# A change to a kernel

A Trainium2 kernel in raw Bass. Each change is traced through the code before it is run; then its result is given, and at the end why.

## The inputs

From the reference program:

~~~python
D_MODEL = 1024
BATCH = 1
SEQ = 512
DEPTH = 1
RET_HEADS = 4
RET_QK_DIM = 128
RET_V_DIM = 256
MLSTM_HEADS = 4
MLSTM_QK_DIM = 128
MLSTM_V_DIM = 256
CONV_WIDTH = 4
CHUNK = 128
ROPE_BASE = 10000.0
N_GROUPS = 4
EXPERTS_PER_GROUP = 8
N_EXPERTS = N_GROUPS * EXPERTS_PER_GROUP
TOP_K = 2
D_EXPERT = 512
MOE_BLOCK = 128
NORM_EPS = 1e-6
RET_QK = RET_HEADS * RET_QK_DIM
RET_V = RET_HEADS * RET_V_DIM
M_QK = MLSTM_HEADS * MLSTM_QK_DIM
M_V = MLSTM_HEADS * MLSTM_V_DIM
IN_SPLITS = (RET_QK, RET_QK, RET_V, RET_V, M_QK, M_QK, M_V, M_V, MLSTM_HEADS, MLSTM_HEADS, D_MODEL, D_MODEL)
D_IN = RET_QK * 2 + RET_V * 2 + M_QK * 2 + M_V * 2 + MLSTM_HEADS * 2 + D_MODEL * 2
kernel_name = "hybrid_retention_mlstm_hmoe"
_drawn_inputs = setup_inputs
def setup_inputs(seed: int = 0) -> dict:
    key = jax.random.key(seed)
    ks = jax.random.split(key, 24)
    L, D = DEPTH, D_MODEL
    def nrm(k, shape, scale):
        return jax.random.normal(k, shape, jnp.float32) * scale
    return {
        "x": nrm(ks[0], (BATCH, SEQ, D), 1.0),
        "norm_mix_w": 1.0 + nrm(ks[1], (L, D), 0.02),
        "w_in": nrm(ks[2], (L, D, D_IN), D ** -0.5),
        "ret_gn_w": 1.0 + nrm(ks[3], (L, RET_V), 0.02),
        "w_ret_branch": nrm(ks[4], (L, RET_V, D), RET_V ** -0.5),
        "mlstm_conv_w": nrm(ks[5], (L, CONV_WIDTH, 1, 2 * M_QK), CONV_WIDTH ** -0.5),
        "mlstm_conv_b": nrm(ks[6], (L, 2 * M_QK), 0.01),
        "b_igate": nrm(ks[7], (L, MLSTM_HEADS), 0.1),
        "b_fgate": jnp.linspace(3.0, 6.0, MLSTM_HEADS, dtype=jnp.float32)[None, :] + nrm(ks[8], (L, MLSTM_HEADS), 0.1),
        "mlstm_gn_w": 1.0 + nrm(ks[9], (L, M_V), 0.02),
        "w_mlstm_branch": nrm(ks[10], (L, M_V, D), M_V ** -0.5),
        "w_out": nrm(ks[11], (L, D, D), D ** -0.5),
        "norm_ffn_w": 1.0 + nrm(ks[12], (L, D), 0.02),
        "w_group": nrm(ks[13], (L, D, N_GROUPS), D ** -0.5),
        "b_group": nrm(ks[14], (L, N_GROUPS), 0.01),
        "w_expert_router": nrm(ks[15], (L, D, N_EXPERTS), D ** -0.5),
        "b_expert_router": nrm(ks[16], (L, N_EXPERTS), 0.01),
        "w_gate": nrm(ks[17], (L, N_EXPERTS, D, D_EXPERT), D ** -0.5),
        "w_up": nrm(ks[18], (L, N_EXPERTS, D, D_EXPERT), D ** -0.5),
        "w_down": nrm(ks[19], (L, N_EXPERTS, D_EXPERT, D), D_EXPERT ** -0.5),
        "norm_final_w": 1.0 + nrm(ks[20], (D,), 0.02),
    }
def setup_inputs(seed=0):
    import zlib
    import numpy as np
    out = dict(_drawn_inputs(seed))
    spreads = {}
    factors = {'ret_gn_w': 16.858,
     'mlstm_conv_b': 4.263,
     'b_igate': 64.0,
     'mlstm_gn_w': 10.724,
     'b_group': 16.979,
     'b_expert_router': 14.912,
     'norm_final_w': 8.726,
     'norm_ffn_w': 5.019}
    for name, (base, spread) in spreads.items():
        noise = np.random.default_rng([zlib.crc32(name.encode()), seed]).standard_normal(out[name].shape)
        drawn = base * np.exp(spread * noise) if base else spread * noise
        out[name] = jnp.asarray(drawn.astype(out[name].dtype))
    for name, factor in factors.items():
        out[name] = (out[name] * factor).astype(out[name].dtype)
    return out
~~~

## The kernel

This version passes the check below. Parts that the changes do not touch are left out, as marked.

~~~python
import concourse.bass as bass
from concourse import mybir
from contextlib import ExitStack
F32 = mybir.dt.float32
F32R = mybir.dt.float32r
F16 = mybir.dt.float16
I32 = mybir.dt.int32
ALU = mybir.AluOpType
ACT = mybir.ActivationFunctionType
AX = mybir.AxisListType
P = 128
T = 512
D = 1024
TT = T // P
KD = D // P
H = 4
DK = 128
DV = 256
DA = DV + 1
NE, NG, EG = 32, 4, 8
FE = 512
KF = FE // P
CAP = 64
ROUNDS = T // CAP
EPS = 1e-6
BIG = 1e30
NO_TOKEN = 1024
KB = 1024
C_RQ, C_RK, C_RV, C_RG = 0, 512, 1024, 2048
C_MQ, C_MK, C_MV, C_MO = 3072, 3584, 4096, 5120
C_IF, C_GR, C_GM = 6144, 6152, 7176
B_RQ, B_RK, B_MQ, B_MK, B_RV, B_MV, B_RG, B_GR, B_GM, B_MO, B_WR, B_WM, B_WO = 0, 1, 2, 3, 4, 6, 8, 10, 12, 14, 16, 18, 20
BLOCKS = 22
IN_COLS = [C_RQ, C_RK, C_MQ, C_MK, C_RV, C_RV + 512, C_MV, C_MV + 512, C_RG, C_RG + 512,
           C_GR, C_GR + 512, C_GM, C_GM + 512, C_MO, C_MO + 512]
CHANNEL_MAJOR = {B_MQ, B_MK, B_GR, B_GR + 1, B_GM, B_GM + 1, B_WR, B_WR + 1, B_WM, B_WM + 1}
RING = 4
FAST = (B_MV, B_GR, B_RG, B_GM, B_MO)
F0 = B_MV
U_11, U_21, U_T1, U_22, U_T2, U_T3, U_T4 = range(7)
PRODUCTS = 7
FAST_ENTRIES = 2 * PRODUCTS * len(FAST)
FAST_HALVES = FAST_ENTRIES
ENTRIES = 4 * (BLOCKS - 2 * len(FAST)) + FAST_ENTRIES
# ... lines 45 to 51 stand in the diff
DECAY_EXPS = (10, 11, 12, 13)
QUERIES = (12, 13, 15, 20)
HALF = P // 2
LEAD = RING - 1
WAKE = 22
MIX_RAW = 3
MOE_RAW = 22
PAIRS = NE // 2
PAIR_CHUNKS = 12
R_CHUNKS = PAIR_CHUNKS * PAIRS
GUEST = 4
K_KDEC = 0
K_TOK = K_KDEC + H
K_LIMIT = K_TOK + TT
K_IDENT = 16
K_RMASK = K_IDENT + P
K_NOTYET = K_RMASK + H * P
K_BEFORE = K_NOTYET + P
K_QDEC = K_BEFORE + P
K_COS = K_QDEC + H * P
K_SIN = K_COS + TT * 64
K_SLOT = K_SIN + TT * 64
K_PRIO = K_SLOT + CAP
K_SELH = K_PRIO + NE
K_END = K_SELH + H * P
K_ROW = K_END
K_ALL = K_ROW + T
GAMMA = [1.0 - 2.0 ** (-5.0 - h) for h in range(H)]
def hybrid_block(nc, x, norm_mix_w, w_in, ret_gn_w, w_ret, conv_w, conv_b, b_i, b_f, mlstm_gn_w, w_mlstm, w_out,
                 norm_ffn_w, w_group, b_group, w_router, b_router, w_gate, w_up, w_down, norm_final_w, consts, out):
    ctx = ExitStack()
    with ctx:
        base = -(-nc.sbuf_base // 64) * 64
        def at(name, kib, shape, dt=F32):
            return nc.alloc_sbuf_tensor_at(name, shape, dt, offset=base + int(kib * KB))
        def sem(name):
            return ctx.enter_context(nc.semaphore(name))
        TOP = 206.8125
        hTh = at("hTh", 0, [P, KD, T], F32R)
        hTl = at("hTl", 16, [P, KD, T], F32R)
        mixTh = at("mixTh", 0, [P, KD, T], F32R)
        mixTl = at("mixTl", 16, [P, KD, T], F32R)
        rqn = at("rqn", 32, [P, TT, 512])
        rqT = at("rqT", 40, [P, H, T])
        rkT = at("rkT", 48, [P, H, T])
        rkn = at("rkn", 56, [P, TT, 512])
        dT = at("dT", 48, [P, H, T])
        Cst = at("Cst", 40, [P, H, DA])
        retTh = at("retTh", 32, [P, KD, T], F32R)
        retTl = at("retTl", 48, [P, KD, T], F32R)
        mrgTh = at("mrgTh", 32, [P, KD, T], F32R)
        mrgTl = at("mrgTl", 48, [P, KD, T], F32R)
        rvo = at("rvo", 64, [P, TT, D])
        msg = at("msg", 40, [P, 4, 512])
        convx = [at(f"convx{s}", k, [P, 4, 3 + T]) for s, k in enumerate((80, 128))]
        rtmp = at("rtmp", 88.25, [P, 2, 512])
        Rst = at("Rst", 88.25, [P, H, DV])
        csg = at("csg", 92.25, [P, T])
        selh = at("selh", 92.25, [H, H * P])
        rsg = [at(f"rsg{s}", k, [P, 512]) for s, k in enumerate((194 + K_QDEC * 4 / KB, 194 + K_COS * 4 / KB, 194 + K_RMASK * 4 / KB, 44.0625))]
        first21 = at("first21", TOP, [P, 4, 256], F32R)
        first21f = at("first21f", TOP + 4, [P, 4, 256])
        first21l = at("first21l", TOP + 4, [P, 4, 256], F32R)
        second = at("second", TOP + 8, [P, 4, 256], F32R)
        secondf = at("secondf", TOP + 12, [P, 4, 256])
        secondl = at("secondl", TOP + 12, [P, 4, 256], F32R)
        fourth = at("fourth", 32, [P, 4, 256], F32R)
        fourthf = at("fourthf", 36, [P, 4, 256])
        fourthl = at("fourthl", 36, [P, 4, 256], F32R)
        thirdf = at("thirdf", 194 + K_QDEC * 4 / KB, [P, 4, 256])
        mrg = at("mrg", 80, [P, KD, T])
        raw_moe = [at(f"raw_moe{s}", k, [P, 4, 512]) for s, k in
                   enumerate([64, 72, 0, 8, 16, 24, 80, 88, 144.0625, 152.0625, 104, 120, TOP, TOP + 8, 32, 40, 48, 56, 96, 112, 194.5625, 186.0625])]
        wh = at("wh", 96, [P, RING, 2, 512], F32R)
        wl = at("wl", 112, [P, RING, 2, 512], F32R)
        xt = at("xt", 128, [P, TT, D])
        mva = at("mva", 128, [P, TT, H, DA])
        x2 = at("x2", 128, [P, TT, D])
        raw_mix = [at(f"raw_mix{s}", k, [P, 4, 512]) for s, k in enumerate((144.0625, 152.0625, 160.0625, 56))]
        raw_first = at("raw_first", 80, [P, 4, 512])
# ... lines 132 to 200 left out
        rsq = small("rsq", [P, DV])
# ... lines 202 to 231 left out
        conv_a, conv_v, conv_s, mqk_ok, wq_ok = (sem(n) for n in (
# ... lines 233 to 339 left out
        def home(p, i, j, s):
            if FAST[p] in (B_GR, B_GM):
                return gate_home(mrg if FAST[p] == B_GR else sgm, i, j, s)
            if FAST[p] == B_MV:
                return mva[:, 2 * i + s, 2 * j:2 * j + 2, 0:DV]
# ... lines 345 to 502 left out
        def _(pe):
# ... lines 504 to 554 left out
            def ret_products(i):
                c, h = ret_step(i)
                cs, hv = slice(c * P, (c + 1) * P), slice(h * DV, (h + 1) * DV)
                pe.wait_ge(r_st, i + 1)
                m = nc.tensor.matmul(cb[:, i % 2, P:P + DV], st[:, i % 2, :], rvo[:, c, hv], start=True, stop=c == 0)
                if i >= 2:
                    pe.wait_ge(r_R, states_by(i - 2))
                if c > 0:
                    m = nc.tensor.matmul(cb[:, i % 2, P:P + DV], rqT[:, h, cs], Rst[:, h, :], start=False, stop=True)
                if c < TT - 1:
                    m = nc.tensor.matmul(cb[:, 2 + i % 2, 0:DV], rkn[:, c, h * P:(h + 1) * P], rvo[:, c, hv], start=True, stop=True)
                m.then_inc(r_o, 1)
            def ml_scores(i):
                c, h = divmod(i, 4)
                cs = slice(c * P, (c + 1) * P)
                if i == 0:
                    pe.wait_ge(r_out, 16)
                    pe.wait_ge(r_R, 12)
                    pe.wait_ge(mqk_ok, 8)
# ... lines 574 to 580 left out
            def ml_products(c, h):
                i, cs = 4 * c + h, slice(c * P, (c + 1) * P)
                pe.wait_ge(m_st, i + 1)
                m = nc.tensor.matmul(cb[:, i % 2, P:P + DA], st[:, i % 2, :], mva[:, c, h, :], start=True, stop=c == 0)
                if c > 0:
                    pe.wait_ge(m_C, i - 3)
                    pe.wait_ge(wq_ok, H)
                    m = nc.tensor.matmul(cb[:, i % 2, P:P + DA], gbc[:, h, cs], Cst[:, h, :], start=False, stop=True)
                if c < TT - 1:
                    pe.wait_ge(m_wk, i + 1)
                    m = nc.tensor.matmul(cb[:, 2 + i % 2, P:P + DA], wk[:, i % 2, :], mva[:, c, h, :], start=True, stop=True)
                m.then_inc(m_o, 1)
            def turn_out(n):
# ... lines 594 to 601 left out
                for t in range(TT):
                    m = turn(cb[:, n % 4, t * P:(t + 1) * P],
                             rvo[:, t, k * P:(k + 1) * P] if n < KD else mva[:, t, k // 2, (k % 2) * P:(k % 2 + 1) * P])
# ... lines 605 to 933 left out
        def _(act):
# ... lines 935 to 987 left out
            def ret_output(i):
# ... lines 989 to 992 left out
                nc.scalar.activation(rsq[:, :], cb[:, i % 2, P:P + DV], ACT.Square, accum_out=ssq[:, 4 * c + h:4 * c + h + 1])
                nc.scalar.activation(rvo[:, c, h * DV:(h + 1) * DV], cb[:, i % 2, P:P + DV], ACT.Copy).then_inc(r_out, 1)
            def ml_output(i):
                c, h = divmod(i, 4)
                act.wait_ge(m_rc, i + 1)
                nc.scalar.activation(mva[:, c, h, 0:DV], cb[:, i % 2, P:P + DV], ACT.Copy, scale=rden[:, i % 2:i % 2 + 1]).then_inc(m_h, 1)
# ... lines 999 to 1012 left out
            def ml_squares(n):
                h, t = (2, 0)[n // TT], n % TT
                act.wait_ge(mo_v, ((4, 4, 6, 6), (2, 2, 8, 8))[n // TT][t])
                for a in range(2):
                    m = nc.scalar.activation(rsq[:, :], mva[:, t, h + a, 0:DV], ACT.Square, accum_out=ssq[:, 4 * (h + a) + t:4 * (h + a) + t + 1])
# ... lines 1018 to 1049 left out
            def block_of(b):
# ... lines 1051 to 1054 left out
                for j in range(4):
# ... lines 1056 to 1069 left out
                    if b in (B_MQ + 1, B_MK + 1):
# ... lines 1071 to 1077 left out
                        if n < 4:
                            nc.scalar.activation(dst[:, j, :], dst[:, j, :], ACT.Silu).then_inc(mqk_ok, 1)
                        else:
                            act.wait_ge(mqk_ok, n)
# ... lines 1082 to 1245 left out
        def _(dve):
# ... lines 1247 to 1303 left out
            def ret_state(i):
# ... lines 1305 to 1308 left out
                if c == 0:
                    V.tensor_copy(Rst[:, h, :], cb[:, 2 + i % 2, 0:DV]).then_inc(r_R, 1)
                else:
                    V.scalar_tensor_tensor(Rst[:, h, :], Rst[:, h, :], GAMMA[h] ** P, cb[:, 2 + i % 2, 0:DV], ALU.mult, ALU.add).then_inc(r_R, 1)
# ... lines 1313 to 1316 left out
            def ml_state(i):
# ... lines 1318 to 1321 left out
                den, tmp = cb[:, i % 2, P + DV:P + DA], rden[:, i % 2:i % 2 + 1]
# ... lines 1323 to 1325 left out
                if c == 0:
                    V.tensor_copy(Cst[:, h, :], cb[:, 2 + i % 2, P:P + DA]).then_inc(m_C, 1)
                elif c < TT - 1:
                    V.scalar_tensor_tensor(Cst[:, h, :], Cst[:, h, :], gex[:, 2, i:i + 1], cb[:, 2 + i % 2, P:P + DA], ALU.mult, ALU.add).then_inc(m_C, 1)
# ... lines 1330 to 1387 left out
            def ret_gated(k):
# ... lines 1389 to 1395 left out
                for a in range(2):
                    hv, n = rvo[:, t, (2 * j + a) * DV:(2 * j + a + 1) * DV], 4 * t + 2 * j + a
                    m = V.scalar_tensor_tensor(hv, hv, rret[:, n:n + 1], home(p, i, j, s)[:, a * DV:(a + 1) * DV], ALU.mult, ALU.mult)
# ... lines 1399 to 1427 left out
            def ml_normed(half, n):
                dve.wait_ge(sq_ok, TT * (n + 2))
                rstd(3 + n, ssq[:, 8 * half:8 * half + 8], 8, DV)
                for t in range(TT):
                    for a in range(2):
                        hv = mva[:, t, 2 * half + a, 0:DV]
                        m = V.tensor_scalar(hv, hv, stat[:, 2, 4 * a + t:4 * a + t + 1], None, ALU.mult)
                m.then_inc(hm_ok, 1)
            def block_of(b):
# ... lines 1437 to 1451 left out
                for j in range(4):
# ... lines 1453 to 1475 left out
                    if b in (B_MQ + 1, B_MK + 1):
# ... lines 1477 to 1484 left out
                        if n >= 4:
                            dve.wait_ge(conv_s, n - 3)
                            V.scalar_tensor_tensor(dst, dst, DK ** -0.5, csg[:, :], ALU.mult, ALU.mult).then_inc(mqk_ok, 1)
# ... lines 1488 to 1505 left out
            def queries(j):
                if j == 0:
                    dve.wait_ge(mqk_ok, 8)
# ... lines 1509 to 1524 left out
            def ml_gated(i, j, s):
# ... lines 1526 to 1529 left out
                hv = mva[:, 2 * i + s, 2 * j:2 * j + 2, 0:DV]
                V.tensor_tensor(hv, hv, home(len(FAST) - 1, i, j, s).rearrange("p (h v) -> p h v", h=2), ALU.mult).then_inc(mo_v, 1)
            def fast_half(p, u, s):
# ... lines 1533 to 1556 left out
                if x == 11:
                    dve.wait_ge(r_out, 16)
                    variance(ssq[:, :], 16, DV)
# ... lines 1560 to 1573 left out
                if x - 2 * PRODUCTS * FAST.index(B_RG) in GATINGS:
                    ret_gated(GATINGS.index(x - 2 * PRODUCTS * FAST.index(B_RG)))
# ... lines 1576 to 1727 left out
            tables(0)
            dve.wait_ge(br_in, 144)
            most = dve.value_load(cnt[0:1, 0:1], min_val=0, max_val=T)
            with dve.Fori(1, ROUNDS, 1) as r:
                with dve.If(most > r * CAP):
                    all_pairs(r - 1)
                    add(r * PAIRS - 1, range(8))
                    tables(r)
            extra = dve.value_load(cnt[0:1, 1:2], min_val=0, max_val=ROUNDS - 1)
            all_pairs(extra)
            for g in range(4):
                t, c = divmod(g, 2)
                dve.wait_ge(fc_ps, g + 1)
                part = x2[:, t, c * 512:(c + 1) * 512]
                V.tensor_tensor(part, part, final_banks(t)[:, c, :], ALU.add).then_inc(fadd, 1)
            def scaled(t, src, cols):
                V.scalar_tensor_tensor(x2[:, t, cols], src, stat[:, 2, t:t + 1], wfin[:, cols], ALU.mult, ALU.mult).then_inc(fin_ok, 1)
            dve.wait_ge(sq_ok, 4 * TT + 1)
            variance(ssq[:, 0:1], 1, D)
            inverse_root(6, 1)
            dve.wait_ge(sq_ok, 4 * TT + 2)
            variance(ssq[:, 1:2], 1, D, 1)
            dve.wait_ge(wf_in, 16)
            scaled(0, x2[:, 0, :], slice(0, D))
            inverse_root(7, 1, 1)
            dve.wait_ge(sq_ok, 4 * TT + 4)
            variance(ssq[:, 2:4], 2, D, 2)
            scaled(1, x2[:, 1, :], slice(0, D))
            inverse_root(8, 2, 2)
            scaled(2, final_banks(2).rearrange("p c n -> p (c n)"), slice(0, D))
            for c in range(2):
                scaled(3, final_banks(3)[:, c, :], slice(512 * c, 512 * (c + 1)))
        @block.gpsimd
        def _(pool):
            pool.memset(onesq[:, :], 1.0).then_inc(zero_ok, 1)
            pool.wait_ge(hTl_ok, 2 * KD)
            pool.memset(wgh[:, :, :].bitcast(F32), 0.0).then_inc(zero_ok, 1)
            pool.memset(convx[0][:, :, 0:3], 0.0)
            pool.memset(convx[1][:, :, 0:3], 0.0).then_inc(zero_ok, 1)
            chain = [0]
            def own(ins):
                chain[0] += 1
                ins.then_inc(p_own, 1)
                pool.wait_ge(p_own, chain[0])
            def rotate(t, src, done):
                if done:
                    pool.wait_ge(rope_ok, done)
                xx = src[:, t, :].rearrange("p (h a d) -> p h a d", h=H, a=2)
                cos = kc[:, K_COS + 64 * t:K_COS + 64 * (t + 1)].unsqueeze(1)
                sin = kc[:, K_SIN + 64 * t:K_SIN + 64 * (t + 1)].unsqueeze(1).to_broadcast([P, H, 64])
                a_ = rtmp[:, 0, :].rearrange("p (h a d) -> p h a d", h=H, a=2)
                b_ = rtmp[:, 1, :].rearrange("p (h a d) -> p h a d", h=H, a=2)
                nc.gpsimd.tensor_tensor(rtmp[:, 0, :].rearrange("p (g d) -> p g d", d=64), src[:, t, :].rearrange("p (g d) -> p g d", d=64),
                                cos.to_broadcast([P, 2 * H, 64]), ALU.mult)
                nc.gpsimd.tensor_tensor(b_[:, :, 0, :], xx[:, :, 1, :], sin, ALU.mult)
                own(nc.gpsimd.tensor_tensor(b_[:, :, 1, :], xx[:, :, 0, :], sin, ALU.mult))
                nc.gpsimd.tensor_tensor(xx[:, :, 0, :], a_[:, :, 0, :], b_[:, :, 0, :], ALU.subtract)
                last = nc.gpsimd.tensor_tensor(xx[:, :, 1, :], a_[:, :, 1, :], b_[:, :, 1, :], ALU.add)
                return last
            pool.wait_ge(c_in, 48)
            for t in range(TT):
                pool.wait_ge(free[t], B_RQ + 1)
                rotate(t, rqn, t).then_inc(rope_ok, 1)
            for t in range(TT):
                pool.wait_ge(free[t], B_RK + 1)
                own(rotate(t, rkn, TT + t))
                kk = rkn[:, t, :].rearrange("p (h d) -> p h d", h=H)
                nc.gpsimd.tensor_tensor(kk, kk, kc[:, K_KDEC:K_KDEC + H].unsqueeze(2).to_broadcast([P, H, DK]), ALU.mult).then_inc(rope_ok, 1)
            pool.wait_ge(grow_ok, 1)
            pool.dma_start(g_dram[0], grow[:, 4, :]).then_inc(gd_out, 16)
            pool.wait_ge(gd_out, 16)
            pool.dma_start(gbc[:, :, :], g_dram.to_broadcast([P, H, T])).then_inc(gb_in, 16)
            G = nc.gpsimd
            lower, upper = slice(0, 256), slice(256, 512)
            low, high = slice(0, 4), slice(4, KD)
            def combined(dst, first, terms):
                for n, (term, op) in enumerate(terms):
                    for k in range(4):
                        m = G.tensor_tensor(dst[:, k, :], (dst if n else first)[:, k, :], term[:, k, :].bitcast(F32), op)
                    if n < len(terms) - 1:
# ... lines 1808 to 1821 stand in the diff
                c0 = IN_COLS[FAST[p] + 1]
                pool.wait_ge(*fast_landed(p, U_T3))
                pool.wait_ge(sum_ok, 6 * p + 2)
                for v in range(2):
                    pool.wait_ge(gd_out, 16 + 16 * (2 * p + v))
                    pool.dma_start(raw_mix[role(p, U_T3)][:, 2 * v:2 * v + 2, :],
                                   w_in[0][512 + 256 * v:768 + 256 * v, c0:c0 + 512].rearrange("(k p) n -> p k n", p=P),
                                   accum_op=ALU.add).then_inc(gd_out, 16)
            pool.wait_ge(st_in, 16 * TT)
            pool.wait_ge(zero_ok, 4)
            def gather(N, n, copies=0, first=False):
                if not first:
                    pool.wait_ge(xT_ps, N * 2)
                pool.sem_inc(past, 1)
                if isinstance(n, int):
                    column = tok_tab[:, n:n + 1]
                else:
                    pool.tensor_copy(tok_now[:, :], tok_tab[:, bass.ds(n, 1)]).then_inc(tok_c, 1)
                    pool.wait_ge(tok_c, copies)
                    pool.sem_inc(past, 1)
                    column = tok_now[:, 0:1]
                pool.indirect_dma_start(xg[:, :], None, x_dram, bass.IndirectOffsetOnAxis(ap=column, axis=0),
                                        bounds_check=T - 1, oob_is_err=False).then_inc(gat, 16)
            def columns(N, n, first=False):
                if not first:
                    pool.wait_ge(yl_ok, N * 2)
                pool.sem_inc(past, 1)
                col = slice(n, n + 1) if isinstance(n, int) else bass.ds(n, 1)
                pool.tensor_copy(now[:, :].unsqueeze(1), slot_tab[:, col, :]).then_inc(now_ok, 1)
            def first_gather(r):
                pool.wait_ge(tab_ok, r + 1)
                gather(r * PAIRS, 0, first=True)
            def all_pairs(r):
                N0 = r * PAIRS
                gather(N0 + 1, 1)
                pool.wait_ge(wt_ok, r + 1)
                columns(N0, 0, first=True)
                with pool.Fori(0, PAIRS - 2, 1) as i:
                    gather(N0 + i + 2, i + 2, r * (PAIRS - 2) + i + 1)
                    columns(N0 + i + 1, i + 1)
                columns(N0 + (PAIRS - 1), PAIRS - 1)
            first_gather(0)
            pool.wait_ge(cnt_ok, 1)
            most = pool.value_load(cnt[0:1, 0:1], min_val=0, max_val=T)
            with pool.Fori(1, ROUNDS, 1) as r:
                with pool.If(most > r * CAP):
                    all_pairs(r - 1)
                    first_gather(r)
            pool.wait_ge(cnt_ok, 2)
            extra = pool.value_load(cnt[0:1, 1:2], min_val=0, max_val=ROUNDS - 1)
            all_pairs(extra)
            pool.wait_ge(y_f[0], extra * (2 * PAIRS) + 2 * PAIRS)
            pool.sem_inc(past, 1)
            pool.dma_start(wfin[:, :], norm_final_w.rearrange("(a d) -> a d", a=1).to_broadcast([P, D])).then_inc(wf_in, 16)
def constants():
    import numpy as np
    f = np.float32
    k = np.zeros((P, K_ALL), f)
    m, l = np.arange(P)[:, None], np.arange(P)[None, :]
    k[:, K_IDENT:K_IDENT + P] = m == l
    for h in range(H):
        g = GAMMA[h]
        k[:, K_RMASK + h * P:K_RMASK + (h + 1) * P] = (m <= l) * f(g ** -float(P))
        k[h, K_SELH + h * P:K_SELH + (h + 1) * P] = 1
        k[:, K_QDEC + h * P:K_QDEC + (h + 1) * P] = (g ** (l + 1.0)).astype(f)
        k[:, K_KDEC + h] = (g ** (P - 1.0 - m[:, 0]) * DK ** -0.5).astype(f)
    k[:, K_NOTYET:K_NOTYET + P] = np.where(m > l, f(BIG), f(0))
    k[:, K_BEFORE:K_BEFORE + P] = m < l
    freq = (f(1.0) / (f(10000.0) ** (np.arange(0, DK, 2, dtype=f) / f(DK)))).astype(f)
    ang = np.arange(T, dtype=f)[:, None] * freq[None, :]
    for t in range(TT):
        k[:, K_COS + 64 * t:K_COS + 64 * (t + 1)] = np.cos(ang[t * P:(t + 1) * P])
        k[:, K_SIN + 64 * t:K_SIN + 64 * (t + 1)] = np.sin(ang[t * P:(t + 1) * P])
        k[:, K_TOK + t] = np.arange(P) + t * P - NO_TOKEN
    k[:, K_SLOT:K_SLOT + CAP] = np.arange(CAP)
    k[:, K_PRIO:K_PRIO + NE] = NE - np.arange(NE)
    k[:, K_LIMIT:K_LIMIT + ROUNDS - 1] = CAP * np.arange(1, ROUNDS)
    k[:, K_ROW:K_ROW + T] = np.arange(T)
    return k
_INS = ['x', 'norm_mix_w', 'w_in', 'ret_gn_w', 'w_ret_branch', 'mlstm_conv_w', 'mlstm_conv_b', 'b_igate', 'b_fgate',
        'mlstm_gn_w', 'w_mlstm_branch', 'w_out', 'norm_ffn_w', 'w_group', 'b_group', 'w_expert_router',
        'b_expert_router', 'w_gate', 'w_up', 'w_down', 'norm_final_w']
# ... lines 1904 to 1920 left out
~~~

## The check

Each version is built for the chip and then run in the instruction-level simulator with its race detector on. The run must end, and the outputs must be finite and agree with the reference within bounds. A version can fail by a data race, a semaphore race, a deadlock, NaN or inf, wrong values, a read of memory that it has not written, or a refusal by the build. The simulator fills memory that was never written with NaN and refuses most reads of bytes that still belong to an earlier tile.

## Change 1, to the kernel above

~~~diff
--- before.py
+++ after.py
@@ -45,7 +45,7 @@
 TURNS = {(4, 4, 1): (0,), (4, 5, 0): (1,), (4, 5, 1): (2,), (4, 6, 0): (3,), (B_WR, 0): (4, 5), (B_WR, 1): (6, 7),
          (B_WR, 3): (8, 9), (B_WR + 1, 0): (10, 11), (B_WR + 1, 1): (12, 13), (B_WR + 1, 2): (14, 15)}
 SUMS = (2, 3, 7, 8)
-GATINGS = (5, 6, 10, 12, 15, 19, 20, 24)
+GATINGS = (5, 6, 11, 12, 15, 19, 20, 24)
 ATTENTION = [17 + (23 * i + 7) // 15 for i in range(16)]
 ML_FIRST = ATTENTION[0]
 DECAYS = (9, 10, 11, 12)
@@ -1808,14 +1808,14 @@
                         own(m)
                 m.then_inc(rope_ok, 1)
             pool.wait_ge(rqT_ok, TT)
-            pool.wait_ge(mqk_ok, 8)
-            pool.memset(mva[:, :, :, DV:DA], 1.0)
             combined(first21f, hTh[:, low, upper].bitcast(F32),
                      ((hTh[:, high, upper], ALU.subtract), (hTl[:, low, upper], ALU.add), (hTl[:, high, upper], ALU.subtract)))
             pool.wait_ge(rope_ok, 2 * TT + 1)
             combined(secondf, first21f, ((hTh[:, low, lower], ALU.subtract), (hTl[:, low, lower], ALU.subtract)))
             pool.wait_ge(rope_ok, 2 * TT + 2)
             combined(fourthf, secondf, ((hTh[:, high, lower], ALU.add), (hTl[:, high, lower], ALU.add)))
+            pool.wait_ge(mqk_ok, 8)
+            pool.memset(mva[:, :, :, DV:DA], 1.0)
             combined(thirdf, hTh[:, low, lower].bitcast(F32),
                      ((hTh[:, low, upper], ALU.subtract), (hTl[:, low, lower], ALU.add), (hTl[:, low, upper], ALU.subtract)))
             for p in range(len(FAST)):
~~~

### Trace

1. Hunk by hunk.
   - `GATINGS` index 2 goes from 10 to 11. This is the position, within `B_RG`'s stretch of fast entries, at which DVE calls `ret_gated(2)`. It touches `rvo`, `rret`, the staging `home` and whatever semaphore the gating increments.
   - On Pool, `pool.wait_ge(mqk_ok, 8)` and the memset of `mva[:, :, :, DV:DA]` leave the place before the first `combined`.
   - Both reappear between the `fourthf` and `thirdf` calls. Touched: `mva`, `first21f`, `secondf`, `fourthf`, and the order relative to `rope_ok`.

2. Counts. Each `combined` ends in `m.then_inc(rope_ok, 1)`. The rotations leave 2*TT = 8, then first gives 9, second 10, fourth 11, third 12. The Pool waits of 9 and 10 still come after the increments that supply them. The memset increments nothing, so neither `rope_ok` nor the `p_own` chain shifts.

3. What did the moved `mqk_ok` wait protect besides `mva`? Three `combined` calls can now run before it.
   - They read `hTh` and `hTl`. Pool waited on `hTl_ok` for 2*KD near its start.
   - `fourthf` occupies 36 to 40 KiB, inside `rqn` (32 to 40). `pool.wait_ge(rqT_ok, TT)` still stands ahead; its incrementers are not printed, but its place is unchanged.
   - `first21f` is TOP+4 to TOP+8 and `secondf` TOP+12 to TOP+16. Constants from 194 KiB, even counted through K_END, take at most 2544*4 B and end by 203.94; even with K_ROW they would end by 205.94, below 206.8125. `convx` lies at 80 and 128. No printed buffer of the convolution stands there; the small allocations are left out.

4. Does the memset still follow the old owner of its bytes? `convx[1]` starts at 128 KiB and takes 8240 B; `mva` takes 16448 B from 128, ending at 144.0625. The wait for 8 travels with the memset and precedes it directly, so the convolution results are still finished with as before.

5. Is the ones column written before its reader? PE reads `mva[:, c, h, :]`, all 257 columns, in `ml_products`. Formerly the memset preceded increment 9 of `rope_ok`; now it precedes only increment 12. A consumer relying on 9, 10 or 11 would be exposed.
   - `ATTENTION[0]` = 17 + 7//15 = 17, while `B_MV` is entry block 0, entries 0 to 13 (seven products, two halves each).
   - By name, `U_T3` is the product that needs the third sum, `hTh` lower minus upper, and `B_MV` results need that product. The third sum is finished by increment 12, after the memset on the same queue.
   - On one Pool queue each core takes its instructions in order, as the Trainium skill's GPSIMD dispatch description states, so the last `thirdf` instruction completing on all eight cores covers the memset. The hand-off from `thirdf` to PE is in left-out lines, but PE cannot form that product without it.

6. Do other `mva` writers collide? `home` and `ml_output` use `0:DV`; the memset uses column DV alone. The bytes are disjoint. `den` is read from PSUM, not from `mva`.

7. Could the later wait close a cycle? `thirdf` was behind `mqk_ok` before and still is. The first three sums are released earlier, which removes edges rather than adding any.

8. Gating. `FAST.index(B_RG)` is 2, so offsets start at x = 28: call 2 moves from x = 38 to 39. Calls stay in increasing order (5, 6, 11, 12, ...), with no duplicate, so `GATINGS.index` still finds all eight.

9. Is anything needing gating 2 issued before x = 39 ends? The turns begin at block 4, x = 56 or later, and the last gating is at 28+24 = 52. The staging has four `rsg` slots for eight pieces. With products in the listed order, pieces finish roughly at offsets 2, 3, then 8, 9, then 10, 11, then 12, 13. The third and fourth pieces are gated second; their slots would be wanted again at 12 and 13. The old list already left gating 3 until 12, one entry before 13; gating 2 at 11 is likewise one before 12.

10. Entries at 8 and 9 would reuse slots freed by gatings 0 and 1 at 5 and 6. The exact slot formula and any count waited on by ACT are left out, so a cycle at x = 39 cannot be excluded entirely, but the spacing matches that of its neighbour. The wait `r_out` at `x == 11` concerns global entry 11 and is unrelated to offset 11.

11. Weighing. The riskiest access is PE's read of the ones column, closed by the memset standing before the `thirdf` sum that every `B_MV` result depends on. The gating slip keeps its order and seems to fit the slot reuse. No printed line yields a failure; a pass is forecast, with the hidden `rsg` hand-off as the remaining risk.

Verdict before the run: it passes the check (chance of passing: 79 in 100).

### Result

The version passed the check. It also gave the right result on a Trainium2 chip.

## Why change 1 passed

A near version failed with a data race:

~~~text
RaceCondition: Single-core race (core 0)
READ(mva_111) without proper synchronization with prior op WRITE(mva_111) which is Pool instruction #96, but this READ is only synchronized with Pool instructions through #95.
Prior Instruction I-14569 :  PL Memset wait:S[mqk_ready]>=8 out=[dt.float32@mva_111_set+256:[[4112, 128], [257, 16]]] mode=Const constant=1065353216 
Current Instruction I-2772 :  PE Matmult wait:S[ml_weighted]>=1 out=[dt.float32@cb_set+128:[[2048, 128], [1, 257]]] in=[dt.float32@mva_111_set:[[4112, 128], [1, 257]], dt.float32@st_158_set:[[256, 128], [1, 128]]] start_tensor_calc=True stop_tensor_calc=True tile_size=(128, 128) tile_position=(0, 0) 
~~~

From that version to this one:

~~~diff
--- before.py
+++ after.py
@@ -1815,8 +1815,8 @@
             pool.wait_ge(rope_ok, 2 * TT + 2)
             combined(fourthf, secondf, ((hTh[:, high, lower], ALU.add), (hTl[:, high, lower], ALU.add)))
+            pool.wait_ge(mqk_ok, 8)
+            pool.memset(mva[:, :, :, DV:DA], 1.0)
             combined(thirdf, hTh[:, low, lower].bitcast(F32),
                      ((hTh[:, low, upper], ALU.subtract), (hTl[:, low, lower], ALU.add), (hTl[:, low, upper], ALU.subtract)))
-            pool.wait_ge(mqk_ok, 8)
-            pool.memset(mva[:, :, :, DV:DA], 1.0)
             for p in range(len(FAST)):
                 c0 = IN_COLS[FAST[p] + 1]
~~~

The column `mva[:, :, :, DV:DA]` is the fragile spot. PE reads all 257 columns of each head in `ml_products`, while the memset that fills column 256 carries no increment of its own. Its completion reaches PE only through a later Pool instruction that signals.

Here the memset stands before the `thirdf` call of `combined`, whose last instruction carries `m.then_inc(rope_ok, 1)`. That call makes the twelfth increment of `rope_ok`, so whoever waits for it also has the ones.

In the near version the memset followed that call. The message shows the result: the matmul reading `[1, 257]` of `mva_111` is synchronized with Pool instructions through #95, and the memset is #96. Instruction #95 is likely the end of `thirdf`, directly before the memset. No later Pool compute instruction signalled PE in time. The lines that differ are only these two, moved across `thirdf`.

The deciding rule comes from the message: an ordering reached through the increment of a Pool compute instruction covers that instruction and the compute instructions before it, never a later one. `pool.wait_ge(mqk_ok, 8)` travels with the memset and still keeps it behind the convolution whose buffer `convx[1]` shares the 128 KiB start. The consumer that waits on the twelfth increment is in left-out lines. The chip run gave the right result.

The trace in hindsight. Step 5 decided it: it set the memset against increments 9 to 12 and found only the twelfth behind it. The near version's message supports this, since its memset lay behind that last increment too. Step 11 is false where it says that every `B_MV` result depends on the `thirdf` sum, and step 5 says the same too broadly: in the order of step 9 the pieces that finish at offsets 2, 3, 8 and 9 come before `U_T3`, which stands at 10 and 11. What carries the argument is that `ATTENTION[0]` is 17, after all of entries 0 to 13. Recounted: `rope_ok` reaches 8 after the rotations, `mva` takes 16448 B and ends at 144.0625 KiB, the constants, even counted through K_END, end by 203.94, `B_RG` starts at 28, and the moved gating at 39.

Step 5 linked `U_T3` to the third sum by name, with the hand-off left out. Steps 9 and 10 guessed the `rsg` spacing and slot reuse from unprinted lines. The pass settles that gating call 2 at offset 11 makes no cycle or race in this run, and that earlier sums harm nothing.

To carry over. When a Pool write without its own increment is moved, find which later Pool compute instruction's increment its reader depends on and check that the write still stands before it.
